# A change to a kernel

A Trainium2 kernel in raw Bass. Each change is traced through the code before it is run; then its result is given, and at the end why.

## The inputs

From the reference program:

~~~python
D_MODEL = 1024
BATCH = 1
SEQ = 256
DEPTH = 2
N_MIXERS = 2
HEAD_DIM = 64
FOX_HEADS = D_MODEL // HEAD_DIM
DIL_HEADS = D_MODEL // HEAD_DIM
DIL_CONFIGS = ((128, 1), (512, 4), (2048, 16))
N_DIL_GROUPS = len(DIL_CONFIGS)
ROPE_THETA = 500000.0
ROPE_DIM = HEAD_DIM // 4
D_FF = 2816
Q_BLOCK = 128
EPS = 1e-6
MACARON_WEIGHT = 0.5
N_SUBLAYERS = 3
N_FOX_LAYERS = (DEPTH + 1) // 2
N_DIL_LAYERS = DEPTH // 2
FOX_IN = 3 * FOX_HEADS * HEAD_DIM + FOX_HEADS
DIL_IN = N_DIL_GROUPS * 3 * DIL_HEADS * HEAD_DIM
D_MIX = D_MODEL
C_CONV = D_MIX // 4
NSA_HEADS = 4
C_NSA = NSA_HEADS * HEAD_DIM
C_SGU = D_MIX // 4
C_POOL = D_MIX // 4
CONV_K = 31
CMP_LEN = 32
CMP_STRIDE = 16
SEL_LEN = 64
SEL_TOPK = 16
WINDOW = 512
SGU_CHUNK = 128
SGU_GROUPS = 4
POOL_WINDOWS = (2, 4, 8, 16)
FFN_DIM = 2816
FFN_CONV_K = 3
ROPE_THETA_2 = 10000.0
RMS_EPS = 1e-6
LN_EPS = 1e-5
NEG_INF = -1e30
FORCE_SCORE = 1e6
N_IN = 2 * C_CONV + C_NSA + 6 * HEAD_DIM + 3 * NSA_HEADS + 2 * C_SGU + C_POOL
def setup_inputs(seed=0):
    out = dict(first_inputs(seed))
    for name, value in second_inputs(seed + 1).items():
        if name != "x":
            out[name + "_2"] = value
    return out
def setup_inputs(seed=0):
    import zlib
    import numpy as np
    out = dict(_drawn_inputs(seed))
    spreads = {}
    factors = {'mod_b': 3.858,
     'norm_g': 5.755,
     'fox_q_g': 8.0,
     'fox_k_g': 8.0,
     'dil_q_g': 8.0,
     'dil_k_g': 8.0,
     'conv_dw_b_2': 90.253,
     'conv_ln_b_2': 200.0,
     'nsa_pe_k_2': 64.0,
     'nsa_pe_v_2': 20.953,
     'sgu_ln_g_2': 24.744,
     'sgu_ln_b_2': 64.0,
     'norm_mix_pre_2': 5.233,
     'norm_mix_post_2': 6.956,
     'norm_ffn_pre_2': 4.793,
     'norm_ffn_post_2': 6.844,
     'conv_ln_g_2': 64.0,
     'nsa_ck_w1_2': 8.0,
     'nsa_ck_w2_2': 8.0,
     'nsa_cv_w1_2': 3.291,
     'sgu_b_2': 8.0,
     'pool_scale_2': 8.0,
     'ffn_conv_b_2': 8.0}
    for name, (base, spread) in spreads.items():
        noise = np.random.default_rng([zlib.crc32(name.encode()), seed]).standard_normal(out[name].shape)
        drawn = base * np.exp(spread * noise) if base else spread * noise
        out[name] = __import__('jax').numpy.asarray(drawn.astype(out[name].dtype))
    for name, factor in factors.items():
        out[name] = (out[name] * factor).astype(out[name].dtype)
    return out
~~~

## The kernel

This version passes the check below. Parts that the changes do not touch are left out, as marked.

~~~python
from contextlib import ExitStack
import numpy as np
import concourse.bass as bass
from concourse import mybir
F32 = mybir.dt.float32
F32R = mybir.dt.float32r
I32 = mybir.dt.int32
ALU = mybir.AluOpType
ACT = mybir.ActivationFunctionType
AX = mybir.AxisListType
P = 128
T = 256
NT = T // P
D = 1024
KC = D // P
LAYERS = 2
HEADS, HD = 16, 64
PAIRS = HEADS // 2
# ... lines 19 to 46 left out
TAPS = 31
# ... lines 48 to 64 left out
MIX_BANKS = (0, 2, 4, 0)
# ... lines 66 to 92 left out
KONST, NKONST = {}, 0
# ... lines 94 to 117 left out
def build(nc, a, out):
    ctx = ExitStack()
    with ctx:
# ... lines 121 to 140 left out
        h_lo = over("h_lo", slab_at["hT"], [P, KC, T], F32R)
        h_hi = over("h_hi", slab_at["h_hi"], [P, KC, T], F32R)
# ... lines 143 to 167 left out
        warm = sb("warm", [P, 1])
        ps = ctx.enter_context(nc.psum_tensor("ps", [P, 8, 512], F32))
# ... lines 170 to 173 left out
        eps_col, ln_eps_col = [konst[:, KONST[n]:KONST[n] + 1] for n in ("eps", "ln_eps")]
# ... lines 175 to 215 left out
        zg = wa[:, :].rearrange("p (t n) -> p t n", t=NT)
# ... lines 217 to 231 left out
        quarter_done = sem("quarter_done")
# ... lines 233 to 254 left out
        a_sig, a_gated, a_T, cv_ready, c_copied, d_copied, b_gelu = [sem(n) for n in ("a_sig", "a_gated", "a_T", "cv_ready", "c_copied", "d_copied", "b_gelu")]
        rot_ready, conv_ready, q_T, qkT_ready, blk_ready = [sem(n) for n in ("rot_ready", "conv_ready", "q_T", "qkT_ready", "blk_ready")]
        hid_sum, hid_ready, kv_sum, kv_ready = [sem(n) for n in ("hid_sum", "hid_ready", "kv_sum", "kv_ready")]
        pool_sum, pool_copied, pool_mix, pool_hi, pool_out = [sem(n) for n in ("pool_sum", "pool_copied", "pool_mix", "pool_hi", "pool_out")]
# ... lines 259 to 270 left out
        def _(sp):
# ... lines 272 to 282 left out
            with sp.Fori(1, whole) as i:
                for r in range(SLOTS):
                    sp.wait_ge(quarter_done, i * (2 * SLOTS) + 2 * (r - SLOTS + 1))
                    sp.dma_start(ring[:, r, :], a["stream"][i * SLOTS + r, :, :]).then_inc(slot_full[r], 16)
            for h in range(whole * SLOTS, HALVES):
                sp.wait_ge(quarter_done, 2 * (h - SLOTS + 1))
# ... lines 289 to 294 left out
        def _(pool):
# ... lines 296 to 301 left out
            def split(f):
                q0 = BASE[f"ffn{f}"] + 5
                def step(j, it):
                    q = q0 + 4 * j
                    pool.wait_ge(w_hi_ready, val(it, q + 1, TURNQ))
                    slot, cs = (q // 2) % SLOTS, slice((q % 2) * QUARTER, (q % 2 + 1) * QUARTER)
                    nc.gpsimd.tensor_tensor(ring_lo[:, slot, cs], ring[:, slot, cs], w_hi[:, q % SPLITS, :], ALU.subtract).then_inc(w_lo_pool, 1)
                for j in range(PEEL):
                    step(j, None)
                with pool.Fori(0, TURNS) as it:
                    for r in range(RING):
                        step(PEEL + r, it)
# ... lines 314 to 348 left out
        def _(pe):
# ... lines 350 to 356 left out
            def quarter(q, it, per, lhs, out_of, first, last, ends=False):
# ... lines 358 to 370 left out
                mm.then_inc(quarter_done, 1)
# ... lines 372 to 382 left out
            def up_turned(q, bank, it, per, fresh):
                for r in range(4):
# ... lines 385 to 397 left out
                    mm.then_inc(quarter_done, 1)
# ... lines 399 to 402 left out
            def down_last(q, count, parts, bank, late=None):
# ... lines 404 to 423 left out
                for kk in tail:
                    three(kk, 1, 1).then_inc(quarter_done, 1)
# ... lines 426 to 507 left out
            def fox():
# ... lines 509 to 541 left out
                def scores(p, turned):
# ... lines 543 to 548 left out
                    col = p * T
# ... lines 550 to 560 left out
                def turn_probs(p):
                    if p == 0:
                        pe.wait_ge(qk_copied, 2)
                    elif p < 7:
                        pe.wait_ge(o_ready, 2 * p)
                    if p == 6:
                        pe.wait_ge(oT_lo, 3)
                    for e in range(2):
                        pe.wait_ge(exp_ready, 2 * p + e + 1)
                        for b in range(3):
                            mm = nc.tensor.transpose(ps[:, PT_BANK[p] + e, b * P:(b + 1) * P], fox_p[e][:, b * P:(b + 1) * P], ident)
                        mm.then_inc(p_T, 1)
# ... lines 573 to 580 left out
                def values(p):
                    for e in range(2):
                        h = 2 * p + e
                        pe.wait_ge(pT_dve, 2 * p + 2)
                        def v(tile):
                            return fox_v[:, tile * D + h * HD:tile * D + (h + 1) * HD]
                        for i in range(2):
                            nc.tensor.matmul(ps[:, PT_BANK[p] + e, FW + HD:FW + 2 * HD], fox_pT[e][:, i * P:(i + 1) * P], v(i), start=(i == 0), stop=(i == 1))
                        nc.tensor.matmul(ps[:, PT_BANK[p] + e, FW:FW + HD], fox_pT[e][:, 2 * P:3 * P], v(0), start=True, stop=True).then_inc(o_sum, 1)
# ... lines 590 to 620 left out
            def attention(G, a_0, qk_all, v_all, bufs):
# ... lines 622 to 625 left out
                def scores(h):
                    if h > 0:
                        pe.wait_ge(max_ready, a_0 + h)
                    for tile, keys in ((1, T), (0, P)):
                        for g in ((1, 0, 2), (0, 1, 2))[tile]:
                            o = DIL_AT[tile] + DIL_ORD[tile].index(g) * T
                            q0 = (h + g) % 2 * HD
                            col = g * PAIRS * T + (h // 2) * T
                            mm = nc.tensor.matmul(psf[:, o:o + keys], bufs["qT"][q0:q0 + HD, col + tile * P:col + tile * P + P],
                                                  bufs["kT"][q0:q0 + HD, col:col + keys], start=True, stop=True)
                    mm.then_inc(s_done, 1)
                def turn_probs(h):
                    pe.wait_ge(exp_ready, a_0 + h + 1)
                    pe.wait_ge(pT_dve, a_0 + h)
                    pe.wait_ge(pT_act, h)
                    for tile in (1, 0):
                        for n, g in enumerate(DIL_ORD[tile]):
                            for k in range(1 + tile):
                                b = 2 * n + k if tile == 1 else 2 * G + n
                                o = DIL_PT + g * 512 + (tile + k) * P
                                mm = nc.tensor.transpose(psf[:, o:o + P], prob[h % 2][:, b * P:(b + 1) * P], ident)
                    mm.then_inc(p_T, 1)
                def values(h):
                    pe.wait_ge(pT_dve, a_0 + h + 1)
                    pe.wait_ge(pT_act, h + 1)
                    if h >= 4:
                        pe.wait_ge(od_ready, h // 2 - 1)
                    r, o = slice(h % 2 * HD, (h % 2 + 1) * HD), DIL_O[h // 2 % 2]
                    def v(g, tile):
                        return bufs["v"][:, g * 2048 + tile * D + h * HD:g * 2048 + tile * D + (h + 1) * HD]
                    for g in range(G):
                        nc.tensor.matmul(psf[r, o:o + T], v(g, 0), dil_pT[h % 2][g][:, 0:T], start=(g == 0), stop=False)
                        mm = nc.tensor.matmul(psf[r, o + P:o + T], v(g, 1), dil_pT[h % 2][g][:, T:T + P], start=False, stop=(g == G - 1))
                    mm.then_inc(o_sum, 1)
# ... lines 660 to 667 left out
                for h in range(HEADS + 2):
                    if h < HEADS:
                        scores(h)
                    if 1 <= h <= HEADS:
                        turn_probs(h - 1)
                    if h >= 2:
                        values(h - 2)
# ... lines 675 to 683 left out
            def mixer(l):
                q0 = BASE[f"mix{l}"]
                bA, bC, bD = MIX_BANKS[0:3]
                def part(j, r, bank):
                    if j == 0:
                        pe.wait_ge(norm_lo, 4 * (6 + 2 * l) + r + 1)
                    def lhs(i, tt):
                        ts = slice(tt * P, (tt + 1) * P)
                        return h_hi[:, 2 * r + i, ts], h_lo[:, 2 * r + i, ts]
# ... lines 693 to 747 left out
                def gating():
                    pe.wait_ge(vn_ready, l + 1)
                    for tt in range(NT):
                        for g in range(4):
                            mm = nc.tensor.matmul(ps[:, 6, tt * C2 + g * HD:tt * C2 + (g + 1) * HD], mixw[:, g * P:(g + 1) * P],
                                                  vn[:, tt, g * HD:(g + 1) * HD], start=True, stop=True)
                    mm.then_inc(sgu_sum, 1)
                def turn_gating():
                    pe.wait_ge(sgu_ready, l + 1)
                    for c in range(2):
                        for tt in range(NT):
                            mm = nc.tensor.transpose(ps[:, 6, c * T + tt * P:c * T + (tt + 1) * P], ysg[:, tt, c * P:(c + 1) * P], ident)
                    mm.then_inc(sgu_T, 1)
                def scores(pair):
# ... lines 762 to 779 left out
                def turn_probs(h):
                    i = NH * l + h
                    pe.wait_ge(np_ready, i + 1)
                    pe.wait_ge(npT_copied, i)
                    pr = nsaP[h % 2]
                    for b in range(6):
                        o = bA * 512 + ((b // 2) * FW + (b % 2 + 1) * P if b < 4 else (b - 4) * FW)
                        nc.tensor.transpose(psf[:, o:o + P], pr[:, b * P:(b + 1) * P], ident)
                    for tile in range(NT):
                        o = NS1 + 2 * P + tile * NCMP
                        mm = nc.tensor.transpose(ps[0:NCMP, bA + 1, 2 * P + tile * P:2 * P + (tile + 1) * P], pr[:, o:o + NCMP], ident)
                    mm.then_inc(np_T, 1)
                def values(h):
                    i = NH * l + h
                    pe.wait_ge(npT_copied, i + 1)
                    vs = lambda w, tile: dv[:, tile, C2 + w * HD:C2 + (w + 1) * HD]
                    dst = ps[h % 2 * HD:(h % 2 + 1) * HD, 7, h // 2 * T:(h // 2 + 1) * T]
                    for w in range(2):
                        nc.tensor.matmul(dst, vs(w, 0), nsaT[:, w * FW:w * FW + T], start=(w == 0), stop=False)
                        nc.tensor.matmul(dst[:, P:T], vs(w, 1), nsaT[:, w * FW + T:(w + 1) * FW], start=False, stop=False)
                    nc.tensor.matmul(dst, vc, nsaT[0:NCMP, 6 * P:8 * P], start=False, stop=True).then_inc(no_sum, 1)
                def out_chunk(kk):
                    down(BASE[f"mix{l}_out"], kk, KC, lambda k, tt: h_parts(MIX_CHUNKS[k], tt), DOWN_BANK)
                for r in range(4):
                    part(0, r, bA)
# ... lines 805 to 811 left out
                turn_qk(0, QKT["qr"], bA)
# ... lines 813 to 818 left out
                part(3, 0, bA)
                compressed()
                part(3, 1, bA)
                pe.wait_ge(kv_ready, l + 1)
                pe.wait_ge(qkT_ready, 2 * l + 2)
                pe.wait_ge(d_copied, l + 1)
# ... lines 825 to 847 stand in the diff
                pe.wait_ge(conv_ready, l + 1)
                mean = k2[:, KONST2["mean"]:KONST2["mean"] + P]
                for c in range(2):
                    mm = nc.tensor.matmul(ps[:, 6, 0:T], mean, cacc[:, c, :], start=(c == 0), stop=(c == 1))
                mm.then_inc(mu_sum, 1)
                out_chunk(3)
                pe.wait_ge(csq_ready, l + 1)
                for c in range(2):
                    mm = nc.tensor.matmul(ps[:, 6, T:2 * T], mean, csq[:, c, :], start=(c == 0), stop=(c == 1))
                mm.then_inc(var_sum, 1)
                pe.wait_ge(no_out, l + 1)
                out_chunk(4)
                down_last(BASE[f"mix{l}_out"], KC, lambda k, tt: h_parts(MIX_CHUNKS[k], tt), DOWN_BANK, (6, conv_out, l + 1))
            pe.wait_ge(x_in, 16 * 2)
# ... lines 862 to 887 left out
        def _(act):
            tick = Tick(act, act_tick)
            def split(first, end, it=None, per=0):
                for q in range(first, min(end, QUARTERS)):
                    half = q // 2
                    if q % 2 == 0 or q == first:
                        act.wait_ge(slot_full[half % SLOTS], val(it, 16 * (half // SLOTS + 1), 16 * (per // (2 * SLOTS))))
                    if q >= SPLITS:
                        act.wait_ge(quarter_done, val(it, q - SPLITS + 1, per))
                    nc.scalar.activation(w_hi[:, q % SPLITS, :], ring[:, half % SLOTS, (q % 2) * QUARTER:(q % 2 + 1) * QUARTER],
                                         ACT.Copy).then_inc(w_hi_ready, 1)
            def split_step(q, it=None, per=0):
                split(q + LEAD, q + LEAD + 4, it, per)
            def norm(m):
                nc.scalar.activation(warm[:, :], eps_col, ACT.Sqrt)
                for tt in range(NT):
                    if m > 0 and tt == 1:
# ... lines 905 to 907 left out
                        tick.mark(nc.scalar.activation(ms[:, 4:5], ms[:, 1:2], ACT.Identity, bias=eps_col))
# ... lines 909 to 917 left out
                    nc.scalar.activation(rms[:, tt:tt + 1], ms[:, tt:tt + 1], ACT.Sqrt, bias=eps_col).then_inc(ms_ready, 1)
            def norm_parts(m):
# ... lines 920 to 923 left out
                for b in range(4):
                    act.wait_ge(norm_T, 4 * m + b + 1)
                    for c in (2 * b, 2 * b + 1):
                        src = ps[:, 4 + b, (c % 2) * T:(c % 2 + 1) * T]
                        if m < 6:
                            ins = nc.scalar.activation(h_hi[:, c, :], src, ACT.Identity, bias=modcol[:, m % 3, 0, c:c + 1],
                                                       scale=modcol[:, m % 3, 1, c:c + 1])
                        else:
                            g = (COLS["mix_pre"] if m % 2 == 0 else COLS["ffn_pre"]) + 8 * ((m - 6) // 2) + c
                            ins = nc.scalar.activation(h_hi[:, c, :], src, ACT.Copy, scale=cols[:, g:g + 1])
# ... lines 934 to 952 left out
            def ffn(f):
                q0 = BASE[f"ffn{f}"]
                def step(j, it):
                    u, b = UPS * f + j, UP_BANKS[j % 2]
                    split_step(q0 + 4 * j, it, TURNQ)
                    act.wait_ge(quarter_done, val(it, q0 + 4 * j + 4, TURNQ))
# ... lines 959 to 968 left out
            def ffn_conv(f):
                q0, v0 = BASE[f"ffn{f}"], UPS * (f - 4)
                def gelu(j, it):
                    v = v0 + j
                    act.wait_ge(fgate_ready, val(it, v + 1))
                    nc.scalar.activation(wc[:, 0:512], wb[:, 0:512], ACT.Gelu_apprx_tanh).then_inc(gelu_ready, 1)
# ... lines 975 to 988 left out
            def qkv(q0, z0, w0, bufs, groups):
                def group(it):
# ... lines 991 to 997 left out
                    for j in range(6):
                        split_step(q0 + 4 * j, it, 24)
                        act.wait_ge(quarter_done, at(q0 + 4 * j + 4, 24))
                        b = UP_BANKS[j % 2]
                        if j < 4:
# ... lines 1003 to 1005 left out
                            nc.scalar.activation(rs16[:, :], ss16[:, :], ACT.Sqrt, bias=eps_col).then_inc(rs_ready, 1)
# ... lines 1007 to 1015 left out
            def fox():
                def squares(z):
                    b = UP_BANKS[FOX_STEPS.index(("qk", z)) % 2]
                    act.wait_ge(quarter_done, BASE["fox"] + FOX_END["qk", z] + 1)
# ... lines 1020 to 1023 left out
                def roots(z):
                    act.wait_ge(ss_ready, z + 1)
                    nc.scalar.activation(rs16[:, :], ss16[:, :], ACT.Sqrt, bias=eps_col).then_inc(rs_ready, 1)
                def keep_v(i):
                    b = UP_BANKS[FOX_STEPS.index(("v", i)) % 2]
                    act.wait_ge(quarter_done, BASE["fox"] + FOX_END["v", i] + 1)
# ... lines 1030 to 1039 left out
                def exps(p):
                    for e in range(2):
                        h = 2 * p + e
                        act.wait_ge(max_ready, h + 1)
                        if h >= 2:
                            act.wait_ge(p_T, h - 1)
                        for i, (lo, hi) in enumerate(((0, T), (T, FW))):
                            ins = nc.scalar.activation(fox_p[e][:, lo:hi], fox_s[e][:, lo:hi], ACT.Exp, scale=-1.0,
                                                       bias=nmax[:, e, i:i + 1], accum_out=lsum[:, h % 4, i:i + 1])
                        ins.then_inc(exp_ready, 1)
                def keep_out(i, c0, c1, bank):
                    act.wait_ge(o_T, i + 1)
                    nc.scalar.activation(h_hi[:, c0:c1, :].rearrange("p c t -> p (c t)"), ps[:, bank, 0:(c1 - c0) * T], ACT.Copy).then_inc(oT_hi, 1)
                for n in range(33):
# ... lines 1054 to 1069 left out
                    if w in FOX_S:
                        exps(FOX_S[w])
# ... lines 1072 to 1076 left out
            def attention(G, a_0, bufs):
# ... lines 1078 to 1080 left out
                for h in range(HEADS + 3):
                    if h >= 4 and h % 2 == 0:
                        p = h // 2 - 2
                        act.wait_ge(od_ready, p + 1)
                        nc.scalar.activation(h_hi[:, p, :], dil_oT[:, p, :], ACT.Copy).then_inc(od_hi, 1)
# ... lines 1086 to 1104 left out
            def mixer(l):
                q0 = BASE[f"mix{l}"]
                bA, bC, bD = MIX_BANKS[0:3]
                segs = [(0, T), (T, 2 * T), (NS1, NS1 + P), (NS1 + P, NS1 + 2 * P),
                        (NS1 + 2 * P, NS1 + 2 * P + NCMP), (NS1 + 2 * P + NCMP, NS1 + NS0)]
                def exps(h):
                    i = NH * l + h
                    act.wait_ge(nmax_ready, i + 1)
                    if h >= 2:
                        act.wait_ge(np_T, i - 1)
                    for k, (lo, hi) in enumerate(segs):
                        ins = nc.scalar.activation(nsaP[h % 2][:, lo:hi], nsaS[h % 2][:, lo:hi], ACT.Exp, scale=-1.0,
                                                   bias=nmax[:, h % 2, k:k + 1], accum_out=lsum[:, h % 4, k:k + 1])
                    ins.then_inc(nexp_ready, 1)
                def weighed(h):
                    i = NH * l + h
                    act.wait_ge(nexp_ready, i + 1)
                    act.wait_ge(nw_ready, i + 1)
                    for k, (lo, hi) in enumerate(segs):
                        pr = nsaP[h % 2][:, lo:hi]
                        ins = nc.scalar.activation(pr, pr, ACT.Copy, scale=rsum[:, h % 2, k:k + 1])
                    ins.then_inc(np_ready, 1)
                split_step(q0)
                act.wait_ge(quarter_done, q0 + 4)
                nc.scalar.activation(wb[:, 0:512].rearrange("p (t n) -> p t n", t=NT), ps[:, bA:bA + 2, C2:2 * C2], ACT.Sigmoid).then_inc(a_sig, 1)
                split(q0 + 7, q0 + 9)
                act.wait_ge(a_T, l + 1)
                nc.scalar.activation(cv[:, :, TAPS - 1:CVW], ps[:, 6, :].rearrange("p (c t) -> p c t", c=2), ACT.Copy).then_inc(cv_ready, 1)
                split(q0 + 9, q0 + 11)
                act.wait_ge(quarter_done, q0 + 8)
# ... lines 1135 to 1138 left out
                nc.scalar.activation(qkT[:, 0:3 * T], psf[:, bA * 512:bA * 512 + 3 * T], ACT.Copy).then_inc(qkT_ready, 1)
# ... lines 1140 to 1142 left out
                split(q0 + 14, q0 + 15)
                act.wait_ge(quarter_done, q0 + 12)
                nc.scalar.activation(gt[:, :, :], ps[:, bD:bD + 2, 384:396], ACT.Sigmoid)
                nc.scalar.activation(dv[:, :, :], ps[:, bD:bD + 2, 0:384], ACT.Copy).then_inc(d_copied, 1)
                act.wait_ge(hid_sum, 2 * l + 2)
                nc.scalar.activation(hid[0:HD, 0:NCMP], ps[0:HD, 6, 0:NCMP], ACT.Gelu_apprx_tanh)
# ... lines 1149 to 1180 stand in the diff
                nc.scalar.activation(h_hi[:, 2:4, :].rearrange("p c t -> p (c t)"), ps[:, 7, :], ACT.Copy).then_inc(no_hi, 1)
                act.wait_ge(var_sum, l + 1)
                nc.scalar.activation(wb[:, 0:T], ps[:, 6, T:2 * T], ACT.Sqrt, bias=ln_eps_col).then_inc(cstd_ready, 1)
                split(q0 + 22, q0 + 23)
                act.wait_ge(cn_ready, l + 1)
                for c in range(2):
# ... lines 1187 to 1189 left out
                nc.scalar.activation(h_hi[:, 0:2, :], hT[:, 0:2, :], ACT.Copy).then_inc(conv_hi, 1)
                split(q0 + 23, q0 + 24 + LEAD - 2)
            def post_norm(end, k, bank):
                o = bank * 512
                nc.scalar.activation(warm[:, :], eps_col, ACT.Sqrt)
# ... lines 1195 to 1197 left out
                nc.scalar.activation(rms[:, 2:3], ms[:, 2:3], ACT.Sqrt, bias=eps_col).then_inc(yms_ready, 1)
# ... lines 1199 to 1202 left out
                tick.mark(nc.scalar.activation(ms[:, 6:7], ms[:, 3:4], ACT.Identity, bias=eps_col))
                act.wait_ge(quarter_done, end)
# ... lines 1205 to 1248 left out
        def _(dve):
            v = nc.vector
            tick = Tick(dve, dve_tick)
            def col(name, i):
                return cols[:, COLS[name] + i:COLS[name] + i + 1]
            def split(first, end, it=None, per=0):
                for q in range(first, min(end, QUARTERS)):
                    if q in POOL_Q:
                        continue
                    dve.wait_ge(w_hi_ready, val(it, q + 1, per))
                    slot, cs = (q // 2) % SLOTS, slice((q % 2) * QUARTER, (q % 2 + 1) * QUARTER)
                    v.tensor_tensor(ring_lo[:, slot, cs], ring[:, slot, cs], w_hi[:, q % SPLITS, :], ALU.subtract).then_inc(w_lo_ready, 1)
            def split_step(q, it=None, per=0):
                split(q + LEAD, q + LEAD + 4, it, per)
            def norm(m):
                for tt in range(NT):
# ... lines 1265 to 1267 left out
                    v.tensor_scalar(xn[:, tt, :], x[:, tt, :], rstd[:, tt:tt + 1], None, ALU.mult).then_inc(xn_ready, 1)
            def norm_parts(m):
                if m > 0 and m != 2:
                    split(NORM_AT[m] + LEAD - 2, NORM_AT[m] + LEAD - 1)
                for b in range(4):
                    dve.wait_ge(norm_hi, 4 * m + b + 1)
                    for c in (2 * b, 2 * b + 1):
                        src = ps[:, 4 + b, (c % 2) * T:(c % 2 + 1) * T]
                        if m < 6:
                            tick.mark(v.tensor_scalar(hT[:, c, :], src, modcol[:, m % 3, 1, c:c + 1], modcol[:, m % 3, 0, c:c + 1], ALU.mult, ALU.add))
                        else:
                            g = col("mix_pre" if m % 2 == 0 else "ffn_pre", 8 * ((m - 6) // 2) + c)
                            ins = v.scalar_tensor_tensor(out=h_lo[:, c, :], in0=src, scalar=g, in1=h_hi[:, c, :], op0=ALU.mult, op1=ALU.subtract)
                    if m < 6:
                        tick.settle()
                        two = slice(2 * b, 2 * b + 2)
                        ins = v.tensor_tensor(h_lo[:, two, :], hT[:, two, :], h_hi[:, two, :], ALU.subtract)
# ... lines 1285 to 1287 left out
            def mod_begin(first, end):
                for q in range(first, end):
                    dve.wait_ge(first_in[q], 16 * len(mod_first[q]))
                    dst = accs[:, q * 512:(q + 1) * 512]
                    for k in range(KC):
# ... lines 1293 to 1296 left out
                        if k == 0:
                            tick.mark(v.tensor_scalar(dst, src, c, None, ALU.mult))
                            continue
                        tick.settle()
                        ins = v.scalar_tensor_tensor(out=dst, in0=src, scalar=c, in1=dst, op0=ALU.mult, op1=ALU.add)
# ... lines 1302 to 1304 left out
            def mod_quarter(q, big, r):
                tmp = wc[:, 0:512]
                dve.wait_ge(mod_in[r], big * 16 + 16)
                for i in range(2):
# ... lines 1309 to 1313 left out
                    if r == 0 and i == 0:
                        tick.mark(v.tensor_scalar(tmp, src, c, None, ALU.mult))
                        continue
                    dst = accs[:, bass.ds(q * 512, 512)] if r == 3 and i == 1 else tmp
                    ins = v.scalar_tensor_tensor(out=dst, in0=src, scalar=c, in1=tmp, op0=ALU.mult, op1=ALU.add)
# ... lines 1319 to 1325 left out
            def mod_cols(layer, subs, k, bank=0):
# ... lines 1327 to 1332 left out
                for s in subs:
                    g = COLS["norm_g"] + layer * 24 + s * 8
                    ins = v.scalar_tensor_tensor(out=modcol[:, s, 1, :], in0=modcol[:, s, 1, :], scalar=1.0, in1=cols[:, g:g + 8],
                                                 op0=ALU.add, op1=ALU.mult)
# ... lines 1337 to 1343 left out
            def update(u, end, s, weight, bank):
                w = (wa, wb)
                for tt, lo, hi in ((0, 0, D), (1, 0, 512), (1, 512, D)):
# ... lines 1347 to 1350 left out
                    else:
                        dve.wait_ge(quarter_done, end)
                    o = (bank + 2 * tt) * 512
                    tick.mark(v.scalar_tensor_tensor(out=w[tt][:, lo:hi], in0=psf[:, o + lo:o + hi], scalar=weight, in1=gate[:, s, lo:hi],
                                                     op0=ALU.mult, op1=ALU.mult))
                    tick.settle()
                    v.tensor_tensor(x[:, tt, lo:hi], x[:, tt, lo:hi], w[tt][:, lo:hi], ALU.add).then_inc(x_half if hi == 512 else x_ready, 1)
            def update_normed(k, s, bank):
                w = (wa, wb)
                for tt in range(NT):
# ... lines 1361 to 1363 left out
                    for lo, hi in ((0, D),) if tt == 0 else ((0, 512), (512, D)):
                        tick.settle()
                        tick.mark(v.scalar_tensor_tensor(out=w[tt][:, lo:hi], in0=psf[:, o + lo:o + hi], scalar=rstd[:, 2 + tt:3 + tt],
                                                         in1=gate[:, s, lo:hi], op0=ALU.mult, op1=ALU.mult))
                        tick.settle()
                        v.tensor_tensor(x[:, tt, lo:hi], x[:, tt, lo:hi], w[tt][:, lo:hi], ALU.add).then_inc(x_half if hi == 512 else x_ready, 1)
            def ffn(f):
# ... lines 1371 to 1374 left out
                def keep(j, it):
                    dve.wait_ge(hid_hi_ready, val(it, UPS * f + j + 1, turn))
                    o, half = val(it, j * 512, turn * 512), (j % 2) * 512
                    v.tensor_tensor(hid_lo[:, bass.ds(o, 512)], wb[:, half:half + 512], hid_hi[:, bass.ds(o, 512)], ALU.subtract).then_inc(hid_ready_all, 1)
                def step(j, it):
# ... lines 1380 to 1388 left out
                    v.tensor_tensor(wb[:, half:half + 512], ps[:, b + 1, :], wa[:, 0:512], ALU.mult).then_inc(h_ready, 1)
# ... lines 1390 to 1418 left out
            def ffn_conv(f):
                q0, v0, l = BASE[f"ffn{f}"], UPS * (f - 4), f - 4
                acc = wb[:, :].rearrange("p (c t) -> p c t", c=4)
                def conv(j, it, pair):
                    b = UP_BANKS[j % 2]
                    dve.wait_ge(quarter_done, val(it, q0 + 4 * j + 4, TURNQ))
# ... lines 1425 to 1446 left out
                def join(j, it):
# ... lines 1448 to 1454 left out
                    v.tensor_tensor(hid_lo[:, o], hid_whole[:, o], hid_hi[:, o], ALU.subtract).then_inc(hid_ready_all, 1)
# ... lines 1456 to 1507 left out
            def forget_logit():
# ... lines 1509 to 1513 left out
                v.scalar_tensor_tensor(out=flog[:, 1, :], in0=flog[:, 0, :], scalar=-1.0, in1=flog[:, 0, :], op0=ALU.mult, op1=ALU.max).then_inc(f_abs, 1)
                dve.wait_ge(f_abs, 1)
                tick.mark(v.tensor_scalar(flog[:, 0, :], flog[:, 0, :], 0.0, None, ALU.min))
            def forget_log():
                tick.settle()
                dve.wait_ge(f_ln, 1)
                v.tensor_tensor(flog[:, 3, :], flog[:, 0, :], flog[:, 3, :], ALU.subtract).then_inc(lf_ready, 1)
            def forget_sums():
# ... lines 1522 to 1524 left out
                v.tensor_tensor(ncum_lo[:, :], ps[0:HEADS, 5, 0:T], ncum_hi[:, :], ALU.subtract).then_inc(cum_ready, 1)
            def qk(q0, z0, groups):
                def group(it):
                    def at(c, per):
                        return c if it is None else it * per + c
                    for j in range(4):
# ... lines 1531 to 1540 left out
                        v.tensor_tensor(qn, heads, rs16[:, :].unsqueeze(2).broadcast_to([P, 16, HD]), ALU.mult).then_inc(qk_read, 1)
# ... lines 1542 to 1563 left out
            def fox():
# ... lines 1565 to 1573 left out
                def gained(z):
                    tick.settle()
                    qn = wb[:, :].rearrange("p (t w h d) -> p w t h d", t=NT, w=2, d=HD)
                    for w, name in enumerate(("fox_q", "fox_k")):
                        gain = rows[:, ROWS[name]:ROWS[name] + HD].unsqueeze(1).unsqueeze(1).broadcast_to([P, NT, 4, HD])
                        ins = v.tensor_tensor(qn[:, w], qn[:, w], gain, ALU.mult)
                    ins.then_inc(qn_ready, 1)
                def maxes(p):
                    causal = KONST["causal"]
                    for e in range(2):
                        h = 2 * p + e
                        dve.wait_ge(s_done, h + 1)
                        if h >= 2:
                            dve.wait_ge(exp_ready, h - 1)
                        for i, (lo, hi) in enumerate(((0, T), (T, FW))):
                            ins = v.tensor_tensor_reduce(out=fox_s[e][:, lo:hi], in0=ps[:, 4 + e, lo:hi], in1=konst[:, causal + lo:causal + hi], scale=-1.0,
                                                         scalar=3.0e38, op0=ALU.add, op1=ALU.min, accum_out=nmax[:, e, i:i + 1])
                        ins.then_inc(max_ready, 1)
# ... lines 1592 to 1598 left out
                def keep_out(i, c0, c1, bank):
                    dve.wait_ge(oT_hi, i + 1)
                    v.tensor_tensor(h_lo[:, c0:c1, :].rearrange("p c t -> p (c t)"), ps[:, bank, 0:(c1 - c0) * T],
                                    h_hi[:, c0:c1, :].rearrange("p c t -> p (c t)"), ALU.subtract).then_inc(oT_lo, 1)
                def out_heads(p):
                    for e in range(2):
# ... lines 1605 to 1608 left out
                        v.tensor_scalar(xn[:, 1, h * HD:(h + 1) * HD], ps[:, PT_BANK[p] + e, FW + HD:FW + 2 * HD], rsum[:, e, 0:1], None, ALU.mult)
                        v.tensor_scalar(xn[:, 0, h * HD:(h + 1) * HD], ps[:, PT_BANK[p] + e, FW:FW + HD], rsum[:, e, 1:2], None, ALU.mult).then_inc(o_ready, 1)
                units = iter(range(MOD_FOX, MOD_FFN))
                for n in range(33):
# ... lines 1613 to 1627 left out
                    if w in FOX_S:
                        maxes(FOX_S[w])
# ... lines 1630 to 1640 left out
            def attention(G, a_0, bufs, masks):
# ... lines 1642 to 1647 left out
                def weighed(p):
                    o = DIL_O[p % 2]
                    dve.wait_ge(od_kept, p + 1)
                    v.tensor_tensor(dil_oT[:, p, :], dil_oT[:, p, :], psf[:, o + T:o + 2 * T], ALU.mult).then_inc(od_ready, 1)
                def low(p):
                    dve.wait_ge(od_hi, p + 1)
                    v.tensor_tensor(h_lo[:, p, :], dil_oT[:, p, :], h_hi[:, p, :], ALU.subtract).then_inc(od_lo, 1)
                for h in range(HEADS + 3):
# ... lines 1656 to 1676 left out
                    if h >= 3 and h % 2 == 1:
                        weighed((h - 3) // 2)
# ... lines 1679 to 1682 left out
            def mixer(l):
                q0 = BASE[f"mix{l}"]
                bA, bC, bD = MIX_BANKS[0:3]
                dve.wait_ge(mix_in, 48 + 32 * l)
                tick.mark(v.memset(cv[:, :, 0:TAPS - 1], 0.0))
                tri = ntri[:, 0:P].unsqueeze(1).broadcast_to([P, 4, P])
                ws = mixw[:, 0:4 * P].rearrange("p (g t) -> p g t", g=4)
                tick.mark(v.scalar_tensor_tensor(out=ws, in0=ws, scalar=-1.0, in1=tri, op0=ALU.mult, op1=ALU.mult))
# ... lines 1691 to 1693 left out
                def maxes(h):
                    i = NH * l + h
                    dve.wait_ge(ns_done, NH * l + h // 2 * 2 + 2)
                    if h >= 2:
                        dve.wait_ge(nexp_ready, i - 1)
                    for k, (lo, hi, b, o) in enumerate(segs):
                        m = KONST2["nsa1"] + lo if lo < NS1 else KONST2["nsa0"] + lo - NS1
                        ins = v.tensor_tensor_reduce(out=nsaS[h % 2][:, lo:hi], in0=ps[:, (bC, bD)[h % 2] + b, o:o + hi - lo], in1=k2[:, m:m + hi - lo], scale=-1.0,
                                                     scalar=3.0e38, op0=ALU.add, op1=ALU.min, accum_out=nmax[:, h % 2, k:k + 1])
                    ins.then_inc(nmax_ready, 1)
                def weigh(h):
                    i = NH * l + h
                    dve.wait_ge(nexp_ready, i + 1)
                    tick.mark(v.reciprocal(rsum[:, h % 2, 0:6], lsum[:, h % 4, 0:6]))
                    tick.settle()
                    v.tensor_tensor(rsum[:, h % 2, 0:6], rsum[:, h % 2, 0:6], g6[:, h, :], ALU.mult).then_inc(nw_ready, 1)
                def take_probs(h):
                    i = NH * l + h
                    dve.wait_ge(np_T, i + 1)
                    if h >= 1:
                        dve.wait_ge(no_sum, i)
                    v.tensor_copy(nsaT[:, 0:768], psf[:, bA * 512:bA * 512 + 768])
                    v.tensor_copy(nsaT[0:NCMP, 768:1024], ps[0:NCMP, bA + 1, C2:512]).then_inc(npT_copied, 1)
                def taps(first, end):
                    for k in range(first, end):
                        for c in range(2):
                            x, w = cv[:, c, k:k + T], col("conv_w", (l * TAPS + k) * 2 + c)
                            if k == 0:
                                ins = v.tensor_scalar(cacc[:, c, :], x, w, col("conv_b", 2 * l + c), ALU.mult, ALU.add)
                            else:
                                tick.settle(1)
                                ins = v.scalar_tensor_tensor(out=cacc[:, c, :], in0=x, scalar=w, in1=cacc[:, c, :], op0=ALU.mult, op1=ALU.add)
                            if (k, c) == (TAPS - 1, 1):
# ... lines 1727 to 1731 left out
                v.tensor_tensor(ac, ps[:, bA:bA + 2, 0:C2], wb[:, 0:512].rearrange("p (t n) -> p t n", t=NT), ALU.mult).then_inc(a_gated, 1)
                split(q0 + 7, q0 + 10)
                dve.wait_ge(cv_ready, l + 1)
                taps(0, 3)
# ... lines 1736 to 1741 left out
                for dst, xx, cs in ((t[0], x1, c), (t[1], x2, s)):
                    tick.mark(v.tensor_tensor(dst, xx, cs, ALU.mult))
                split(q0 + 10, q0 + 11)
                for dst, xx, cs in ((t[2], x2, c), (t[3], x1, s)):
                    tick.mark(v.tensor_tensor(dst, xx, cs, ALU.mult))
# ... lines 1747 to 1753 left out
                ins.then_inc(blk_ready, 1)
                tick.settle()
                tick.mark(v.tensor_tensor(ov[:, :, :, 0:32], t[0], t[1], ALU.subtract))
                tick.mark(v.tensor_tensor(ov[:, :, :, 32:64], t[2], t[3], ALU.add))
                tick.settle()
                v.tensor_copy(rot[:, :, 384:448], rot[:, :, 256:320]).then_inc(rot_ready, 1)
# ... lines 1760 to 1790 stand in the diff
                tick.settle()
# ... lines 1792 to 1806 stand in the diff
                for tt in range(NT):
                    tick.mark(v.tensor_scalar(vn[:, tt, :], zg[:, tt, C2:512], lnv[:, 2 * tt:2 * tt + 1], lnv[:, 4 + tt:5 + tt], ALU.subtract, ALU.mult))
                tick.settle()
                ln = [mixw[:, 4 * P + 2 * HD + i * C2:4 * P + 2 * HD + (i + 1) * C2].unsqueeze(1).broadcast_to([P, NT, C2]) for i in range(2)]
# ... lines 1811 to 1835 stand in the diff
                v.tensor_tensor(flat(h_lo, 2), ps[:, 7, :], flat(h_hi, 2), ALU.subtract).then_inc(no_out, 1)
                dve.wait_ge(cstd_ready, l + 1)
                tick.mark(v.reciprocal(wb[:, 0:T], wb[:, 0:T]))
                tick.settle()
                dve.wait_ge(cd_ready, l + 1)
                v.tensor_tensor(cd, cd, wb[:, 0:T].unsqueeze(1).broadcast_to([P, 2, T]), ALU.mult).then_inc(cn_ready, 1)
                split(q0 + 22, q0 + 23)
                dve.wait_ge(conv_hi, l + 1)
                v.tensor_tensor(flat(h_lo, 0), flat(hT, 0), flat(h_hi, 0), ALU.subtract).then_inc(conv_out, 1)
# ... lines 1845 to 1856 left out
            v.tensor_tensor(wf_lo[:, :, :], wf[:, :, :], wf_hi[:, :, :], ALU.subtract).then_inc(wf_ready, 1)
# ... lines 1858 to 2012 left out
~~~

## The check

Each version is built for the chip and then run in the instruction-level simulator with its race detector on. The run must end, and the outputs must be finite and agree with the reference within bounds. A version can fail by a data race, a semaphore race, a deadlock, NaN or inf, wrong values, a read of memory that it has not written, or a refusal by the build. The simulator fills memory that was never written with NaN and refuses most reads of bytes that still belong to an earlier tile.

## Change 1, to the kernel above

~~~diff
--- before.py
+++ after.py
@@ -825,23 +825,23 @@
                 scores(0)
                 pooled()
                 part(3, 2, bA)
+                scores(1)
                 mixed()
-                scores(1)
                 part(3, 3, bA)
-                pe.wait_ge(b_gelu, l + 1)
-                turn_probs(0)
                 pe.wait_ge(pool_out, l + 1)
                 pe.wait_ge(nmax_ready, NH * (l + 1))
                 out_chunk(0)
+                pe.wait_ge(b_gelu, l + 1)
+                turn_probs(0)
+                out_chunk(1)
                 values(0)
                 turn_probs(1)
-                out_chunk(1)
+                gating()
                 values(1)
-                gating()
                 turn_probs(2)
+                turn_gating()
                 values(2)
                 turn_probs(3)
-                turn_gating()
                 pe.wait_ge(sgu_out, l + 1)
                 out_chunk(2)
                 values(3)
@@ -1149,32 +1149,31 @@
                 nc.scalar.activation(hid[HD:P, 0:NCMP], ps[HD:P, 7, 0:NCMP], ACT.Gelu_apprx_tanh).then_inc(hid_ready, 1)
                 split(q0 + 15, q0 + 16)
                 exps(0)
+                split(q0 + 16, q0 + 17)
+                exps(1)
                 act.wait_ge(pool_sum, l + 1)
                 nc.scalar.activation(pT, ps[:, 7, :], ACT.Copy).then_inc(pool_copied, 1)
-                split(q0 + 16, q0 + 17)
-                exps(1)
-                weighed(0)
-                weighed(1)
-                split(q0 + 17, q0 + 18)
-                act.wait_ge(quarter_done, q0 + 16)
-                nc.scalar.activation(zg[:, :, :], ps[:, bA:bA + 2, :], ACT.Gelu_apprx_tanh).then_inc(b_gelu, 1)
                 act.wait_ge(pool_mix, l + 1)
                 for c in range(2):
                     o = COLS["pool_s"] + 2 * l + c
                     ins = nc.scalar.activation(h_hi[:, 6 + c, :], ps[:, 7, c * T:(c + 1) * T], ACT.Copy, scale=cols[:, o:o + 1])
                 ins.then_inc(pool_hi, 1)
-                split(q0 + 18, q0 + 19)
+                weighed(0)
+                act.wait_ge(quarter_done, q0 + 16)
+                nc.scalar.activation(zg[:, :, :], ps[:, bA:bA + 2, :], ACT.Gelu_apprx_tanh).then_inc(b_gelu, 1)
+                split(q0 + 17, q0 + 18)
+                weighed(1)
                 act.wait_ge(zvar_ready, l + 1)
                 nc.scalar.activation(lnv[:, 4:6], lnv[:, 0:4].rearrange("p (t w) -> p t w", t=NT)[:, :, 1], ACT.Sqrt, bias=ln_eps_col).then_inc(zstd_ready, 1)
+                split(q0 + 18, q0 + 19)
                 exps(2)
                 weighed(2)
-                split(q0 + 19, q0 + 20)
                 exps(3)
                 weighed(3)
-                split(q0 + 20, q0 + 21)
+                split(q0 + 19, q0 + 20)
                 act.wait_ge(sgu_T, l + 1)
                 nc.scalar.activation(h_hi[:, 4:6, :].rearrange("p c t -> p (c t)"), ps[:, 6, :], ACT.Copy).then_inc(sgu_hi, 1)
-                split(q0 + 21, q0 + 22)
+                split(q0 + 20, q0 + 22)
                 act.wait_ge(cd_ready, l + 1)
                 nc.scalar.activation(csq[:, :, :], cd[:, :, :], ACT.Square).then_inc(csq_ready, 1)
                 act.wait_ge(no_sum, NH * (l + 1))
@@ -1760,31 +1759,31 @@
                 split(q0 + 12, q0 + 13)
                 taps(3, 5)
                 split(q0 + 13, q0 + 14)
-                taps(5, 7)
+                taps(5, 13)
                 split(q0 + 14, q0 + 15)
-                taps(7, 10)
                 dve.wait_ge(d_copied, l + 1)
                 for k, (tt, b) in enumerate(branch):
                     src = gt[:, tt, :].rearrange("p (h b) -> p h b", b=3)[:, :, b]
                     late = k2[:, KONST2["late"]:KONST2["late"] + 1] if k == 4 else 1.0
                     tick.mark(v.tensor_scalar(g6[:, :, k], src, late, None, ALU.mult))
-                taps(10, 14)
                 dve.wait_ge(kv_sum, 3 * l + 3)
                 v.tensor_copy(kcT, ps[:, 6, 32:32 + NCMP])
                 v.tensor_copy(vc, ps[0:NCMP, 7, 64:64 + HD]).then_inc(kv_ready, 1)
                 split(q0 + 15, q0 + 16)
-                taps(14, 16)
                 maxes(0)
                 maxes(1)
-                taps(16, 17)
+                taps(13, 14)
                 weigh(0)
                 split(q0 + 16, q0 + 17)
+                maxes(2)
+                maxes(3)
+                dve.wait_ge(pool_hi, l + 1)
+                for c in range(2):
+                    ins = v.scalar_tensor_tensor(out=h_lo[:, 6 + c, :], in0=ps[:, 7, c * T:(c + 1) * T], scalar=col("pool_s", 2 * l + c),
+                                                 in1=h_hi[:, 6 + c, :], op0=ALU.mult, op1=ALU.subtract)
+                ins.then_inc(pool_out, 1)
                 weigh(1)
-                taps(17, 19)
-                maxes(2)
-                split(q0 + 17, q0 + 18)
-                maxes(3)
-                taps(19, 21)
+                taps(14, 18)
                 dve.wait_ge(b_gelu, l + 1)
                 for tt in range(NT):
                     tick.mark(v.bn_stats(bnst[:, tt * 6:tt * 6 + 6], zg[:, tt, C2:512]))
@@ -1792,15 +1791,9 @@
                 for tt in range(NT):
                     ins = v.bn_aggr(lnv[:, 2 * tt:2 * tt + 2], bnst[:, tt * 6:tt * 6 + 6])
                 ins.then_inc(zvar_ready, 1)
-                taps(21, 23)
-                dve.wait_ge(pool_hi, l + 1)
-                for c in range(2):
-                    ins = v.scalar_tensor_tensor(out=h_lo[:, 6 + c, :], in0=ps[:, 7, c * T:(c + 1) * T], scalar=col("pool_s", 2 * l + c),
-                                                 in1=h_hi[:, 6 + c, :], op0=ALU.mult, op1=ALU.subtract)
-                ins.then_inc(pool_out, 1)
+                split(q0 + 17, q0 + 18)
                 take_probs(0)
-                split(q0 + 18, q0 + 19)
-                taps(23, 25)
+                taps(18, 20)
                 dve.wait_ge(zstd_ready, l + 1)
                 tick.mark(v.reciprocal(lnv[:, 4:6], lnv[:, 4:6]))
                 tick.settle()
@@ -1811,25 +1804,27 @@
                 tick.mark(v.tensor_tensor(vn, vn, ln[0], ALU.mult))
                 tick.settle()
                 v.tensor_tensor(vn, vn, ln[1], ALU.add).then_inc(vn_ready, 1)
+                split(q0 + 18, q0 + 19)
                 weigh(2)
                 take_probs(1)
-                split(q0 + 19, q0 + 20)
-                weigh(3)
-                taps(25, 28)
+                taps(20, 22)
                 dve.wait_ge(sgu_sum, l + 1)
                 fv = ps[:, 6, :].rearrange("p (t n) -> p t n", t=NT)
                 for g in range(4):
                     gs = slice(g * HD, (g + 1) * HD)
                     ins = v.scalar_tensor_tensor(out=ysg[:, :, gs], in0=fv[:, :, gs], scalar=col("sgu_b", 4 * l + g), in1=zg[:, :, gs], op0=ALU.add, op1=ALU.mult)
                 ins.then_inc(sgu_ready, 1)
+                weigh(3)
                 take_probs(2)
-                split(q0 + 20, q0 + 21)
-                taps(28, TAPS)
+                taps(22, 24)
+                split(q0 + 19, q0 + 20)
                 flat = lambda w, c: w[:, c:c + 2, :].rearrange("p c t -> p (c t)")
                 dve.wait_ge(sgu_hi, l + 1)
                 v.tensor_tensor(flat(h_lo, 4), ps[:, 6, :], flat(h_hi, 4), ALU.subtract).then_inc(sgu_out, 1)
+                taps(24, 26)
                 take_probs(3)
-                split(q0 + 21, q0 + 22)
+                taps(26, TAPS)
+                split(q0 + 20, q0 + 22)
                 dve.wait_ge(mu_sum, l + 1)
                 v.tensor_tensor(cd, cacc, ps[:, 6, 0:T].unsqueeze(1).broadcast_to([P, 2, T]), ALU.subtract).then_inc(cd_ready, 1)
                 dve.wait_ge(no_hi, l + 1)
~~~

### Trace

1. Hunks in order.
- PE mixer: `scores(1)` moves ahead of `mixed()`. The `b_gelu` wait and `turn_probs(0)` move behind `out_chunk(0)`. `out_chunk(1)`, `gating()` and `turn_gating()` move earlier. Touches banks 0-1 (bA), the score banks (bC, bD), 6, 7 and DOWN_BANK.
- ACT mixer: `exps(1)` moves before the pool copy. The `pool_hi` block moves ahead of `weighed(0)`, of the wait `quarter_done, q0 + 16` and of the gelu. `split` calls for q0+17 to q0+21 shift. Touches `h_hi[:, 6:8]`, `pT`, `zg`, `w_hi`.
- DVE mixer: taps are redistributed. `maxes(2)`, `maxes(3)` and the `pool_out` block move before `weigh(1)`, and the `pool_out` block also before the `b_gelu` wait. Splits move later. Touches `h_lo[:, 6:8]`, `nsaS`, `cacc`, `ring_lo`.

2. Do the taps still cover 0 to 30 once? The new calls are (0,3), (3,5), (5,13), (13,14), (14,18), (18,20), (20,22), (22,24), (24,26), (26,31). They are contiguous and in order, and `conv_ready` still belongs to the last tap. The accumulation is intact.

3. Are the splits complete and in order? ACT does 16, 17, 18, 19, then (20,22), then 22 and 23 onward. DVE does 15, 16, 17, 18, 19, (20,22), 22. Each quarter is done once on each engine, so the counts of `w_hi_ready` are unchanged.

4. Can PE, ACT and DVE block one another at the start?
- `scores(1)` comes after `part(3, 2, bA)`. Its own waits are in left-out lines. If it needs `nmax_ready` at NH*l+2, `maxes(0)` and `maxes(1)` on DVE precede anything that depends on `scores(1)`.
- ACT `exps(1)` needs `nmax_ready` 2, which the same pair supplies. It then copies the pool sums, and `mixed()` gets `pool_copied`.
- DVE `maxes(2)` needs `ns_done` 4 from `scores(1)` and `nexp_ready` 1. `maxes(3)` needs `nexp_ready` 2. Then `pool_hi` needs `pool_mix`, which `mixed()` supplies.

No cycle appears in this stretch.

5. Can they block later, with l = 0?
- PE `out_chunk(0)` needs `pool_out` 1, `nmax_ready` 4 and the quarter split q0+16, which DVE has issued before `maxes(2)`.
- `turn_probs(0)` needs `np_ready` 1 from `weighed(0)`.
- `out_chunk(1)` needs q0+17: ACT splits it after the gelu and DVE after `zvar_ready`, neither of which waits for PE beyond `part(3,3)`.
- Middle trip: `values(0)` needs `npT_copied` 1. `turn_probs(1)` needs `np_ready` 2, and `weighed(1)` gets `nw_ready` 2 from `weigh(1)`. `exps(2)` needs `np_T` 1 and `exps(3)` needs `np_T` 2.
- `gating()` needs `vn_ready`, given before `weigh(2)`. `turn_gating()` needs `sgu_ready`, given before `weigh(3)`.
- Last trip: `turn_probs(3)` needs `np_ready` 4 and `npT_copied` 3, and `take_probs(2)` precedes the `sgu_hi` wait. `take_probs(3)` needs `np_T` 4 and `no_sum` 3, both issued by PE before its wait on `sgu_out`.
- Tail: DVE finishes the taps before `split(q0 + 20, q0 + 22)`, so PE passes `conv_ready` and `out_chunk(3)` without it.

Every wait is met, so no deadlock is found.

6. Is bank 7 shared safely? `mixed()` produces what ACT reads through `pool_mix`, and DVE reads it after `pool_hi`. `values(0)` first writes `ps[..., 7, ...]` after PE has passed `pe.wait_ge(pool_out, l + 1)`. The PSUM document's rule that two engines must be kept apart by bank and quadrant is met by that wait.

7. Are banks 0-1 safe? `part(3, ...)` writes them and the gelu reads them. `turn_probs(0)` follows `pe.wait_ge(b_gelu, l + 1)`, which sits directly in front of it. Later turns wait on `npT_copied`. Closed by those two lines.

8. Is bank 6 safe? `gating()` is followed by `sgu_ready`, then `turn_gating()`, `sgu_T`, `sgu_hi` and `sgu_out`. The mean matmul into bank 6 comes after PE's wait on `sgu_out`. The chain is whole.

9. What did the moved `pool_hi` block stand behind? The removed order on ACT was `act.wait_ge(quarter_done, q0 + 16)`, the gelu, then `h_hi[:, 6 + c, :]`. The new order is `act.wait_ge(pool_mix, l + 1)`, the write of `h_hi[:, 6 + c, :]`, `weighed(0)`, and only then `quarter_done, q0 + 16`. Does anything still read the old `h_hi[:, 6:8]` at that time?

The projection takes its operand from `return h_hi[:, 2 * r + i, ts], h_lo[:, 2 * r + i, ts]`. For `part(3, 3, bA)`, r = 3 and i = 0, 1 give chunks 6 and 7. PE issues `mixed()` first and `part(3, 3, bA)` directly after it. `pool_mix` comes from `mixed()`, so it tells nothing about the later `part(3, 3, bA)`.

10. Does another ACT wait order the write behind `part(3, 3)`? Preceding ACT waits are `nmax_ready` NH*l+2, `pool_sum`, and those in `split(q0 + 16, q0 + 17)`, which asks `quarter_done` for q0 + 17 - SPLITS. Completion of `part(3, 3)` is `quarter_done` q0 + 16, which would need SPLITS = 1. With SPLITS = 1 ACT would stop there: `pool_copied` comes later on ACT, and PE needs it in `mixed()` before `part(3, 3)`. So no wait covers the read in any working setting. `part` has no wait on `pool_hi` either.

The ScalarE write to chunks 6 and 7 and the TensorE read of them are unordered. The page on the architecture calls unsynced concurrent access to the same memory a real hazard, since the engines run independently.

11. Does the same hold for the low half? DVE now writes `h_lo[:, 6 + c, :]` after `maxes(3)` and `pool_hi`, before `dve.wait_ge(b_gelu, l + 1)`. `b_gelu` used to imply q0 + 16. `ns_done` comes from `scores(1)`, before `part(3, 3)`. `split(q0 + 16, q0 + 17)` on DVE waits only for `w_hi_ready`. This is a second unordered write against the same reader. `pool_out` itself holds PE back only from `out_chunk(0)` on, after the part.

12. Weighing. The order of waits shows no hang, and the PSUM banks are protected. The lost order is on `h_hi[:, 6:8]` and `h_lo[:, 6:8]`: the pooled branch overwrites the normed input while the last quarter of the fourth projection may still read it. The values could also be wrong if the writes land first, but the missing order exists on every schedule, and the detector should meet it in layer 0. The forecast is a data race on `h_hi` chunks 6 and 7, ACT write against PE read.

Verdict before the run: it fails with a data race (chance of passing: 4 in 100).

### Result

The version failed with a data race.

~~~text
RaceCondition: Single-core race (core 0)
WRITE(h_hi_54) without proper synchronization with prior op READ(h_hi_54) which is PE instruction #7880, but this WRITE is only synchronized with PE instructions through #7877.
Prior Instruction I-5485 :  PE Matmult out=[dt.float32@ps_set:[[4096, 128], [1, 512]]] in=[dt.float32r@w_hi_51_set+3072:[[4096, 128], [1, 512]], dt.float32r@h_hi_54_set+1536:[[2048, 128], [1, 128]]] start_tensor_calc=False stop_tensor_calc=False tile_size=(128, 128) tile_position=(0, 0) 
Current Instruction I-9251 : ACT Activation wait:S[pool_mix]>=1 out=[dt.float32r@h_hi_54_set+1536:[[2048, 128], [1, 256]]] in=[dt.float32@ps_set+3584:[[4096, 128], [1, 256]], 0, dt.float32@cols_set+360:[[732, 128], [1, 1]], 0] func=ActivationFunctionType.Copy 
~~~

## Trying a fix

Step 9 found it. `h_hi_54_set+1536` is chunk 6 (6 × 256); the reader, PE instruction #7880, is a matmul of `part(3, 3, bA)`. The ACT write's wait `pool_mix` >= 1 reaches only #7877. Step 11's low-half write follows `pool_hi`, so ordering ACT mends both.

~~~diff
--- before.py
+++ after.py
@@ -1155,4 +1155,5 @@
                 nc.scalar.activation(pT, ps[:, 7, :], ACT.Copy).then_inc(pool_copied, 1)
                 act.wait_ge(pool_mix, l + 1)
+                act.wait_ge(quarter_done, q0 + 16)
                 for c in range(2):
                     o = COLS["pool_s"] + 2 * l + c
@@ -1160,5 +1161,4 @@
                 ins.then_inc(pool_hi, 1)
                 weighed(0)
-                act.wait_ge(quarter_done, q0 + 16)
                 nc.scalar.activation(zg[:, :, :], ps[:, bA:bA + 2, :], ACT.Gelu_apprx_tanh).then_inc(b_gelu, 1)
                 split(q0 + 17, q0 + 18)
~~~

ACT now writes chunks 6 and 7 only after `part(3, 3, bA)` has finished, and DVE follows through `pool_hi`. The gelu stays behind the same wait. PE needs only `pool_copied` and the split of q0 + 15 to finish that part, both supplied earlier, so no deadlock is expected. The remaining risk is a hidden fault in left-out lines, such as a buffer that `pT` shares or the waits inside `down`. Chance of passing: 85 in 100.

The patched version passed the check.

The pass confirms that the moved wait closes the reported race and that no race, deadlock or wrong value appears behind it; the patched version was not run on a chip. It cures the fault. It gives up the overlap of the pool write, and of `weighed(0)` behind it, with `part(3, 3, bA)`; `weighed(0)` could stand ahead of the wait. The forecast's "PE needs only `pool_copied` and the split" guesses at left-out lines of `mixed()`, `scores` and `part`.

## Why change 1 failed

The Trainium skill's big-picture page gives the rule: engines run independently, and unsynced access to the same memory is a real hazard. Before the change, `act.wait_ge(quarter_done, q0 + 16)` and the gelu stood ahead of the pool write on ACT, so all 16 projection quarters were done; DVE inherited that order through `pool_hi`. A chip could multiply pooled values as if they were normed input; not run.

The trace in hindsight. The forecast was right. Steps 9 and 10 decided it, and both hold.

The message settles the `h_hi` half only. The `h_lo` race of step 11 is not named; by the code it was open too, and the patched version closes it, since `pool_hi` there follows the `quarter_done` wait. Step 10 does not weigh the `slot_full` wait inside `split`; its DMA waits on `quarter_done` only to 2 * (h - SLOTS + 1), so it falls short for SLOTS above 1. Steps 4 and 5 lean on left-out waits in `scores` and `down`. The patched version's pass shows no deadlock with the moved wait; the order of the failing version was not run to its end.

To carry over. When a buffer is reused in place and its overwrite is moved ahead of another wait on the same engine, list every reader of the old contents and check which remaining wait covers the last one on each engine; a semaphore from an earlier PE step does not cover a matmul issued after it.
